# A change to a kernel

A Trainium2 kernel in Tile for eight cores. Each change is traced through the code before it is run; then its result is given, and at the end why.

## The inputs

From the reference program:

~~~python
D_MODEL = 1024
BATCH = 1
SEQ = 1024
DEPTH = 2
CTX_LEN = 256
GRID_W = 64
HEAD_DIM = 64
AXIS_DIM = HEAD_DIM // 2
ATTN_WIDTH = D_MODEL // 2
N_Q_HEADS = ATTN_WIDTH // HEAD_DIM
N_KV_HEADS = N_Q_HEADS // 4
KV_WIDTH = N_KV_HEADS * HEAD_DIM
FOURIER_WIDTH = D_MODEL // 4
FOURIER_GROUP = 64
N_FOURIER_GROUPS = FOURIER_WIDTH // FOURIER_GROUP
GMLP_WIDTH = D_MODEL // 4
GMLP_HEAD = 64
N_GMLP_HEADS = GMLP_WIDTH // GMLP_HEAD
CHUNK = 128
Q_BLOCK = 128
MIX_WIDTH = ATTN_WIDTH + FOURIER_WIDTH + GMLP_WIDTH
IN_WIDTH = ATTN_WIDTH + 2 * KV_WIDTH + FOURIER_WIDTH + 2 * GMLP_WIDTH
SPLITS = [ATTN_WIDTH, ATTN_WIDTH + KV_WIDTH, ATTN_WIDTH + 2 * KV_WIDTH,
          ATTN_WIDTH + 2 * KV_WIDTH + FOURIER_WIDTH,
          ATTN_WIDTH + 2 * KV_WIDTH + FOURIER_WIDTH + GMLP_WIDTH]
D_FF = 4 * D_MODEL
ROPE_THETA = 10000.0
EPS = 1e-6
kernel_name = 'hybrid_fourier_gmlp_gqa_prefix_dit'
_drawn_inputs = setup_float32
def setup_float32(seed: int = 0) -> dict:
    key = jax.random.key(0)
    ks = jax.random.split(key, 17)
    f32 = jnp.float32
    n = lambda k, s: jax.random.normal(k, s, dtype=f32)
    return {
        'x': n(ks[0], (BATCH, SEQ, D_MODEL)),
        'c': n(ks[1], (BATCH, D_MODEL)),
        'ctx': n(ks[2], (BATCH, CTX_LEN, D_MODEL)),
        'c_ctx': n(ks[3], (D_MODEL,)),
        'w_ada': n(ks[4], (DEPTH, D_MODEL, 6 * D_MODEL)) * (0.5 * D_MODEL ** -0.5),
        'b_ada': n(ks[5], (DEPTH, 6 * D_MODEL)) * 0.01,
        'norm1_g': 1.0 + 0.02 * n(ks[6], (DEPTH, D_MODEL)),
        'norm2_g': 1.0 + 0.02 * n(ks[7], (DEPTH, D_MODEL)),
        'w_in': n(ks[8], (DEPTH, D_MODEL, IN_WIDTH)) * D_MODEL ** -0.5,
        'q_norm_g': 1.0 + 0.02 * n(ks[9], (DEPTH, HEAD_DIM)),
        'k_norm_g': 1.0 + 0.02 * n(ks[10], (DEPTH, HEAD_DIM)),
        'gmlp_v_g': 1.0 + 0.02 * n(ks[11], (DEPTH, GMLP_WIDTH)),
        'w_spatial': n(ks[12], (DEPTH, N_GMLP_HEADS, CHUNK, CHUNK)) * CHUNK ** -0.5,
        'b_spatial': n(ks[13], (DEPTH, N_GMLP_HEADS, CHUNK)) * 0.02,
        'w_out': n(ks[14], (DEPTH, MIX_WIDTH, D_MODEL)) * MIX_WIDTH ** -0.5,
        'w_mlp1': n(ks[15], (DEPTH, D_MODEL, D_FF)) * D_MODEL ** -0.5,
        'w_mlp2': n(ks[16], (DEPTH, D_FF, D_MODEL)) * D_FF ** -0.5,
    }
def setup_float32(seed=0):
    import zlib
    import numpy as np
    out = dict(_drawn_inputs(seed))
    spreads = {}
    factors = {'ctx': 8.0,
     'c_ctx': 2.922,
     'b_ada': 2.698,
     'norm1_g': 8.0,
     'norm2_g': 4.478,
     'q_norm_g': 8.0,
     'k_norm_g': 8.0,
     'gmlp_v_g': 8.0,
     'b_spatial': 8.0}
    for name, (base, spread) in spreads.items():
        noise = np.random.default_rng([zlib.crc32(name.encode()), seed]).standard_normal(out[name].shape)
        drawn = base * np.exp(spread * noise) if base else spread * noise
        out[name] = __import__('jax').numpy.asarray(drawn.astype(out[name].dtype))
    for name, factor in factors.items():
        out[name] = (out[name] * factor).astype(out[name].dtype)
    return out
def setup_inputs():
    return {k: jnp.asarray(v).astype(jnp.bfloat16) for k, v in setup_float32(0).items()}
~~~

## The kernel

This version passes the check below. Parts that the changes do not touch are left out, as marked.

~~~python
import math
import ml_dtypes
import numpy as np
import concourse.bass as bass
import concourse.tile as tile
from concourse import mybir
BF = mybir.dt.bfloat16
F32 = mybir.dt.float32
ACT = mybir.ActivationFunctionType
ALU = mybir.AluOpType
AX = mybir.AxisListType
EPS = 1e-6
GROUPS = [list(range(8))]
P = 128
NT = 160
CORES = ("core_a", "core_b", "hbm")
def input_shard_spec():
    return {
        "x": (None, CORES, None),
        "ctx": (None, CORES, None),
        "c": (None, CORES),
        "c_ctx": (CORES,),
        "w_ada": (None, CORES, None),
    }
def _bf(a):
    return np.ascontiguousarray(np.asarray(a, dtype=np.float64)).astype(ml_dtypes.bfloat16)
# ... lines 27 to 70 left out
def _rope_consts():
    out = np.zeros((8, 128, 256), np.float32)
    inv = 10000.0 ** (-np.arange(0, 32, 2, dtype=np.float64) / 32)
    for r in range(8):
        t = r * 128 + np.arange(128)
        ar = inv[:, None] * (t // 64)[None, :]
        ac = inv[:, None] * (t % 64)[None, :]
        ang = np.concatenate([ar, ar, ac, ac], axis=0)
        out[r, :, :128] = np.tile(np.cos(ang), (2, 1))
        out[r, :, 128:] = np.tile(np.sin(ang), (2, 1))
    return out
VF = 386
CV, CF, CG = 0, 130, 386
CPAY = 642
def kernel(tc, ins, outs):
# ... lines 86 to 92 left out
    ET = mybir.EngineType
    with ExitStack() as es:
# ... lines 95 to 100 left out
        def ps(dtype=F32):
            return psum.tile([P, 512 if dtype == F32 else 1024], dtype, name="ps")
        def after(dma, other):
            tc.add_manual_dep(
                dma.ins, other.ins.name,
                mybir.DependencyInfo(mybir.DependencyClass.Sync, mybir.DependencyReason.DATA), reason="pace")
        def load(dst, src, gate=None, eng=None):
            d = (eng or nc.sync).dma_start(out=dst, in_=src)
            if gate is not None:
                after(d, gate)
            return d
        def exp_tables():
            nc.scalar.preload_act_table_set("natural_log_exp_and_others")
        def warm(n):
            t = ps()
            for _ in range(n):
                nc.tensor.matmul(t[:, 0:512], cst[:, 0:128], cst[:, 0:512], start=True, stop=True)
        exp_tables()
        cs = const.tile([P, 2], BF, name="cs")
        load(cs[:, 0:1], ins["c"].rearrange("o p -> p o"))
        load(cs[:, 1:2], ins["c_ctx"].rearrange("(p o) -> p o", o=1), eng=nc.scalar)
        w_ada = ins["w_ada"]
        ada_t = [wpool.tile([P, 6144], BF, name="w16") for _ in range(2)]
        cst = const.tile([P, 768], BF, name="cst")
# ... lines 125 to 128 left out
        xn = tmp.tile([P, 1024], BF, name="nsq", bufs=1)
        cn = tmp.tile([32, 1024], BF, name="relu", bufs=2)
        load(xn[:], ins["x"][0])
        prm = const.tile([P, 128], BF, name="prm")
# ... lines 133 to 136 left out
        def win_src(l):
            return ins["w_in"][l].rearrange("(kc p) f -> p kc f", p=P)
        win = {0: wpool.tile([P, 8, 1536], BF, name="win", bufs=1)}
        prm2 = const.tile([16, 128], BF, name="prm2")
        eps = const.tile([P, 1], F32, name="eps")
# ... lines 142 to 148 left out
        ce = const.tile([P, 2], F32, name="ce")
        sil = const.tile([P, 4], BF, name="sil")
        cmin = const.tile([P, 2], F32, name="cmin")
        nc.vector.tensor_scalar(cmin[:], cs[:], -1.0, 80.0, ALU.mult, ALU.min)
        nc.scalar.activation(ce[:], cmin[:], ACT.Exp)
        nc.vector.tensor_scalar_add(ce[:], ce[:], 1.0)
# ... lines 155 to 158 left out
        KK = [const.tile([P, 8, NT], BF, name=f"KK{g}") for g in range(2)]
        nc.gpsimd.memset(KK[0][64:128], 1.0)
        nc.vector.memset(KK[1][0:64], 0.0)
        nc.gpsimd.memset(KK[1][0:1], 1.0)
        qa = [const.tile([P, 4, 128], BF, name=f"qa{g}") for g in range(2)]
        qc = [const.tile([P, 4, 32], BF, name=f"qc{g}") for g in range(2)]
        nc.vector.memset(qc[0][64:128], 0.0)
        nc.vector.memset(qc[1][0:64], 0.0)
        half = [slice(0, 64), slice(64, 128)]
        mrow = [64, 0]
        nc.vector.memset(qa[0][64:128], 0.0)
        nc.vector.memset(qa[1][0:64], 0.0)
        pay = const.tile([P, VF], BF, name="pay")
        nc.vector.memset(pay[:, 64:65], 1.0)
        nc.vector.memset(pay[:, 129:130], 1.0)
        cpays = []
        for l in range(2):
            cp = const.tile([P, CPAY if l == 0 else 130], BF, name=f"cpay{l}")[96:128, :]
            nc.vector.memset(cp[:, 64:65], 1.0)
            nc.vector.memset(cp[:, 129:130], 1.0)
            cpays.append(cp)
        def ada_partial(dst, l, lo, hi):
            t = ps()
            for gc in range(lo, hi):
                nc.tensor.matmul(t[:, (gc - lo) * 4:(gc - lo) * 4 + 4], ada_t[l][:, gc * 128:(gc + 1) * 128], sil[:], start=True, stop=True)
            tv = t[:, 0:(hi - lo) * 4].rearrange("p (m s c) -> p m s c", s=2, c=2)
            dv = dst.rearrange("p (m c) -> p m c", c=2)
            nc.vector.tensor_copy(dv, tv[:, :, 0, :])
            nc.vector.tensor_tensor(dv, dv, tv[:, :, 1, :], ALU.add)
        def gather(pairs, pattern, **sizes):
            trig = []
            with tc.collective(replica_groups=GROUPS, shared_outs=[d for d, _ in pairs], sems=len(pairs)) as cc:
                incs = []
                for (dst, src), sem in zip(pairs, cc.sems):
                    incs.append(cc.remote_dma_broadcast_einops(dst, src, remote_sem=sem, repeat=pattern, sizes=sizes or None))
                    trig.append(cc.last_trigger)
                for (dst, src), sem, inc in zip(pairs, cc.sems, incs):
                    cc.wait_inc(sem, inc, acquire=[dst])
            return trig
        mod = [const.tile([P, 48, 2], F32, name=f"mod{l}") for l in range(2)]
        scl = [[const.tile([P, 8, 2], F32, name=f"scl{l}{w}") for w in range(2)] for l in range(2)]
        def finish_mod(l, lo, hi, g, eng=nc.vector):
            red = tmp.tile([P, 96], F32, name="red")
            n = (hi - lo) * 2
            if eng is nc.vector:
                eng.tensor_reduce(red[:, 0:n], g.rearrange("p r m -> p m r"), AX.X, ALU.add)
            else:
                eng.tensor_tensor(g[:, 0:4, :], g[:, 0:4, :], g[:, 4:8, :], ALU.add)
                eng.tensor_tensor(g[:, 0:2, :], g[:, 0:2, :], g[:, 2:4, :], ALU.add)
                eng.tensor_tensor(red[:, 0:n], g[:, 0, :], g[:, 1, :], ALU.add)
            eng.tensor_tensor(
                mod[l][:, lo:hi, :], red[:, 0:n].rearrange("p (m c) -> p m c", c=2),
                pc[:, l * 48 + lo:l * 48 + hi].unsqueeze(2).to_broadcast([P, hi - lo, 2]), ALU.add)
        def finish_scale(l, w):
            m = 1 if w == 0 else 4
            nc.vector.scalar_tensor_tensor(
                scl[l][w][:], mod[l][:, m * 8:m * 8 + 8, :], 1.0,
                pc[:, 96 + w * 16 + l * 8:104 + w * 16 + l * 8].unsqueeze(2).to_broadcast([P, 8, 2]), ALU.add, ALU.mult)
        class Norm:
            def __init__(self, l, w, n):
                self.l, self.w, self.n = l, w, n
                self.sq = tmp.tile([P, 8, NT], BF, name="nsq", bufs=1)
                self.t = ps()
                self.done = 0
            def square(self, a, b):
                n = self.n
                nc.scalar.activation(self.sq[:, a:b, 0:n], xT[:, a:b, 0:n], ACT.Square)
            def sums(self, upto):
                n = self.n
                for kc in range(self.done, upto):
                    nc.tensor.matmul(self.t[:, 0:n], ones, self.sq[:, kc, 0:n], start=kc == 0, stop=kc == 7, skip_group_check=True)
                self.done = upto
            def rstd(self):
                n = self.n
                self.rs = tmp.tile([P, NT], F32, name="nrs", bufs=1)
                nc.scalar.activation(self.rs[:, 0:n], self.t[:, 0:n], ACT.Ln, bias=eps[:], scale=1.0 / 1024)
                nc.scalar.activation(self.rs[:, 0:n], self.rs[:, 0:n], ACT.Exp, scale=-0.5)
                self.xr = tmp.tile([P, 8, NT], F32, name="nxr", bufs=1)
                self.h = tmp.tile([P, 8, NT], BF, name="h", bufs=1)
            def scaled(self, kc):
                n = self.n
                nc.vector.tensor_tensor(self.xr[:, kc, 0:n], xT[:, kc, 0:n], self.rs[:, 0:n], ALU.mult)
            def out(self, kc, dve=(0, 3, 6)):
                l, w, n, h, xr = self.l, self.w, self.n, self.h, self.xr
                sh = 0 if w == 0 else 3
                s0, b0 = scl[l][w][:, kc, 0:1], mod[l][:, sh * 8 + kc, 0:1]
                if kc in dve:
                    nc.vector.tensor_scalar(h[:, kc, 0:128], xr[:, kc, 0:128], s0, b0, ALU.mult, ALU.add)
                else:
                    nc.scalar.activation(h[:, kc, 0:128], xr[:, kc, 0:128], ACT.Identity, bias=b0, scale=s0)
                if n > 128:
                    nc.gpsimd.tensor_scalar(
                        h[:, kc, 128:NT], xr[:, kc, 128:NT], scl[l][w][:, kc, 1:2],
                        mod[l][:, sh * 8 + kc, 1:2], ALU.mult, ALU.add)
            def finish(self, dve=(0, 3, 6)):
                for kc in range(8):
                    self.scaled(kc)
                    if kc:
                        self.out(kc - 1, dve)
                self.out(7, dve)
        h0 = tmp.tile([P, 8, NT], BF, name="h", bufs=1)
        pa = const.tile([P, 32], F32, name="pa")
        pag = const.tile([P, 8, 32], F32, name="pag")
# ... lines 262 to 266 left out
        xT = act.tile([P, 8, NT], F32, name="xT")
        ssq = const.tile([P, 2], F32, name="ssq")
        rst = const.tile([P, 2], F32, name="rst")
        nc.gpsimd.memset(ssq[:], 1024.0)
        junk = tmp.tile([P, 1024], F32, name="nxr", bufs=1)
        nc.scalar.activation(junk[:], xn[:], ACT.Square, accum_out=ssq[:, 0:1])
        junc = tmp.tile([32, 1024], BF, name="qn", bufs=1)
        nc.vector.tensor_tensor_reduce(junc[:], cn[:], cn[:], 1.0, 0.0, ALU.mult, ALU.add, accum_out=ssq[0:32, 1:2])
        for a, b in ((0, 1), (1, 2)):
            nc.scalar.activation(rst[:, a:b], ssq[:, a:b], ACT.Ln, bias=eps[:], scale=1.0 / 1024)
            nc.scalar.activation(rst[:, a:b], rst[:, a:b], ACT.Exp, scale=-0.5)
        dg2 = const.tile([P, 2, 128], BF, name="dg2")
        dgc = const.tile([32, 2, 32], BF, name="dgc")
        def diag(d, i, rs):
            nc.vector.tensor_scalar_mul(d[:, 0, :], i, rs)
            nc.vector.scalar_tensor_tensor(d[:, 1, :], i, rs, d[:, 0, :], ALU.mult, ALU.subtract)
        diag(dg2, ident, rst[:, 0:1])
        diag(dgc, cst[0:32, 0:32], rst[0:32, 1:2])
# ... lines 285 to 299 left out
        rope = const.tile([P, 256], F32, name="rope")
        load(rope[:], rop_d[bass.ds(pid, 1)].rearrange("o p f -> (o p) f"), gate0)
        qnat = wpool.tile([P, 8, 512], BF, name="w16")
# ... lines 303 to 306 left out
        vgb = const.tile([P, 2, 256], BF, name="vgb")
        wsn = const.tile([P, 8, 128], BF, name="wsn")
        cor = const.tile([P, 2464], BF, name="cor")
# ... lines 310 to 313 left out
        pc = const.tile([P, 128], F32, name="pc")
        pc2 = const.tile([P, 16], F32, name="pc2")
        nc.tensor.transpose(prm_t[:, 0:128], prm[:], ident)
        nc.vector.tensor_copy(pc[:], prm_t[:, 0:128])
        finish_mod(0, 0, 16, pag[:])
        finish_scale(0, 0)
        for kc in range(2):
            for i in range(2):
                nc.tensor.matmul(xh[kc % 2][:, 0:128], xn[:, kc * 128:(kc + 1) * 128], dg2[:, i, :], start=i == 0, stop=i == 1, skip_group_check=True)
        for kc in range(8):
            for i in range(2):
                nc.tensor.matmul(xhc[:, kc * 32:kc * 32 + 32], cn[:, kc * 128:(kc + 1) * 128], dgc[:, i, :], start=i == 0, stop=i == 1, skip_group_check=True)
        for kc in range(2, 8):
            for i in range(2):
                nc.tensor.matmul(xh[kc % 2][:, kc // 2 * 128:kc // 2 * 128 + 128], xn[:, kc * 128:(kc + 1) * 128], dg2[:, i, :], start=i == 0, stop=i == 1, skip_group_check=True)
        hcf = tmp.tile([P, 8, 32], F32, name="q1", bufs=1)
        xcv = xhc[:, 0:256].rearrange("p (k t) -> p k t", k=8)
        for i in range(4):
            if i == 0:
                nc.vector.tensor_tensor(hcf[:], xcv, scl[0][0][:, :, 1:2].to_broadcast([P, 8, 32]), ALU.mult)
                nc.gpsimd.tensor_tensor(h0[:, :, 128:NT], hcf[:], mod[0][:, 0:8, 1:2].to_broadcast([P, 8, 32]), ALU.add)
            for kc in (2 * i, 2 * i + 1):
                s0, b0, src = scl[0][0][:, kc, 0:1], mod[0][:, kc, 0:1], xh[kc % 2][:, kc // 2 * 128:kc // 2 * 128 + 128]
                if kc % 2 == 0:
                    nc.vector.tensor_scalar(h0[:, kc, 0:128], src, s0, b0, ALU.mult, ALU.add)
                else:
                    nc.scalar.activation(h0[:, kc, 0:128], src, ACT.Identity, bias=b0, scale=s0)
        nc.vector.tensor_copy(xT[:, 0:8, 0:128], tx[:, 0:1024].rearrange("p (k t) -> p k t", k=8))
        nc.scalar.copy(xT[:, :, 128:160], tcx[:, 0:256].rearrange("p (k t) -> p k t", k=8))
        def q_cols(q, copy):
            for g in range(2):
                copy(
                    win[0][:, q * 4:q * 4 + 4, 0:512].rearrange("p k (j g d) -> p k j g d", j=4, g=2)[:, :, :, g, :],
                    qnat[:, q * 4:q * 4 + 4, :].rearrange("p k (g j d) -> p k j g d", j=4, g=2)[:, :, :, g, :])
        rotf = const.tile([P, 128], F32, name="rotf")
        nc.vector.tensor_copy(rotf[:], rotm)
        t = ps(BF)
        pc2_t = t
        def finish_pc2():
            nc.tensor.transpose(pc2_t[:, 0:16], prm2[:], cst[0:16, 0:16])
            nc.vector.tensor_copy(pc2[:], pc2_t[:, 0:16])
        wsT, wsc, bst = [], [], []
        def prep_gmlp(l):
            t = ps(BF)
            for h in range(4):
                nc.tensor.transpose(t[:, h * 128:(h + 1) * 128], wsn[:, l * 4 + h, :], ident)
            w = const.tile([P, 4, 128], BF, name=f"wsT{l}")
            nc.scalar.copy(w[:], t[:, 0:512].rearrange("p (h q) -> p h q", h=4))
            wsT.append(w)
            yield
            b = const.tile([P, 4, 64], BF, name=f"bst{l}")
            nc.gpsimd.tensor_copy(b[:], pc2[:, 4 + l * 4:8 + l * 4].unsqueeze(2).to_broadcast([P, 4, 64]))
            bst.append(b)
            if l == 0:
                yield
                t = ps()
                for h in range(4):
                    nc.tensor.matmul(t[:, h * 32:(h + 1) * 32], wsn[:, h, :], ownp, start=True, stop=True)
                own = const.tile([P, 128], BF, name="wown")
                nc.scalar.copy(own[:], t[:, 0:128])
                yield
                t = ps()
                for b in range(2):
                    nc.tensor.matmul(t[:, b * 128:(b + 1) * 128], selc[:, b, :], own[:], start=True, stop=True)
                sel = const.tile([P, 2, 4, 32], BF, name="wsel")
                nc.scalar.copy(sel[:], t[:, 0:256].rearrange("p (b h i) -> p b h i", b=2, h=4))
                wsc.append(sel)
        def rstd_from(dst, src, scale):
            nc.scalar.activation(dst, src, ACT.Ln, bias=eps[0:src.shape[0], :], scale=scale)
            nc.scalar.activation(dst, dst, ACT.Exp, scale=-0.5)
        def v_gate(gv, n, l, vh, cp):
            g = tmp.tile([P, 2, 256], F32, name="vg", bufs=1)
            s = tmp.tile([P, 2, 256], F32, name="vs", bufs=1)
            q = tmp.tile([P, 8], F32, name="vr", bufs=1)
            nh = n * 4
            gf, sf = [t[:, 0:n, :].rearrange("p n f -> p (n f)") for t in (g, s)]
            nc.scalar.activation(gf, gv, ACT.Gelu_apprx_tanh)
            yield
            nc.scalar.activation(sf, gf, ACT.Square)
            nc.vector.tensor_reduce(q[:, 0:nh], sf.rearrange("p (h d) -> p h d", d=64), AX.X, ALU.add)
            nc.gpsimd.tensor_tensor(s[:, 0:n, :], g[:, 0:n, :], vgb[:, l:l + 1, :].to_broadcast([P, n, 256]), ALU.mult)
            yield
            rstd_from(q[:, 0:nh], q[:, 0:nh], 1.0 / 64)
            for i, (dst, rows) in reversed(list(enumerate(((vh, slice(0, P)), (cp, slice(96, P)))[0:n]))):
                m = P if i == 0 else 32
                nc.gpsimd.tensor_tensor(
                    dst.rearrange("p (h d) -> p h d", h=4), s[rows, i, :].rearrange("p (h d) -> p h d", h=4),
                    q[rows, i * 4:i * 4 + 4].unsqueeze(2).to_broadcast([m, 4, 64]), ALU.mult)
        def load_wout(l, gate=None):
            t = wpool.tile([P, 8, 1024], BF, name="w16")
            w = ins["w_out"][l]
            for g in range(2):
                load(t[g * 64:(g + 1) * 64, 0:4, :], w[g * 256:(g + 1) * 256, :].rearrange("(j d) c -> d j c", d=64), gate)
            load(t[:, 4:8, :], w[512:1024, :].rearrange("(k p) c -> p k c", p=P), gate)
            return t
        def load_w1(l, i, gate=None):
            t = wpool.tile([P, 8, 1024], BF, name="w16")
            s = ins["w_mlp1"][l].rearrange("(kc p) f -> p kc f", p=P)
            for q in range(2):
                load(t[:, :, q * 512:(q + 1) * 512], s[:, :, i * 1024 + q * 512:i * 1024 + (q + 1) * 512], gate)
            return t
        def load_w2(l, i):
            t = wpool.tile([P, 8, 1024], BF, name="w16")
            s = ins["w_mlp2"][l][i * 1024:(i + 1) * 1024, :].rearrange("(kc p) f -> p kc f", p=P)
            for q in range(2):
                load(t[:, q * 4:(q + 1) * 4, :], s[:, q * 4:(q + 1) * 4, :])
            return t
        wout = {}
        w1 = {0: [], 1: []}
        for l in range(2):
            ctx_q = l == 0
            nq = NT if ctx_q else P
            W = win[l]
            h = nm.h if l else h0
            if l:
                nc.gpsimd.memset(qa[0][64:128], 0.0)
                nc.gpsimd.memset(qa[1][0:64], 0.0)
            psk = ps()
            psq = [ps(), ps()]
            psv, psf = ps(), ps()
            def q_mm(hf, kc, first):
                for jj in range(2):
                    nc.tensor.matmul(
                        psq[hf][:, jj * nq:(jj + 1) * nq], W[:, kc, (hf * 2 + jj) * 128:(hf * 2 + jj + 1) * 128], h[:, kc, 0:nq],
                        start=first and jj == 0, stop=kc == 7, skip_group_check=True)
            for kc in range(8):
                nc.tensor.matmul(psk[:, 0:NT], W[:, kc, 512:640], h[:, kc, :], start=kc == 0, stop=kc == 7)
                if l == 0:
                    nc.tensor.matmul(psv[:, 0:128], h[:, kc, 0:128], W[:, kc, 640:768], start=kc == 0, stop=kc == 7)
                else:
                    q_mm(0, kc, kc == 0)
            if l == 0:
                finish_pc2()
            ksq = tmp.tile([P, NT], BF, name="ksq", bufs=1)
            nc.scalar.activation(ksq[:], psk[:, 0:NT], ACT.Square)
            qn = tmp.tile([P, 4, nq], F32, name="qn", bufs=1)
            qsq, qrs, q1 = {}, {}, {}
            qt = {}
            def js(hf):
                return slice(hf * 2, hf * 2 + 2)
            def q_sq(hf):
                qsq[hf] = tmp.tile([P, 2, nq], BF, name="qsq", bufs=1)
                nc.scalar.activation(qsq[hf][:], psq[hf][:, 0:2 * nq].rearrange("p (j t) -> p j t", j=2), ACT.Square)
            def q_blk(hf):
                qt[hf] = ps()
                nc.tensor.matmul(qt[hf][:, 0:2 * nq], blk, qsq[hf][:], start=True, stop=True)
            def q_rstd(hf):
                qrs[hf] = tmp.tile([P, 2, nq], F32, name="qrh", bufs=1)
                rstd_from(qrs[hf][:], qt[hf][:, 0:2 * nq].rearrange("p (j t) -> p j t", j=2), 1.0 / 64)
            def q_norm(hf):
                nc.vector.scalar_tensor_tensor(
                    qn[:, js(hf), :], psq[hf][:, 0:2 * nq].rearrange("p (j t) -> p j t", j=2),
                    pc2[:, l:l + 1], qrs[hf][:], ALU.mult, ALU.mult)
            def q_rot(hf):
                qt[hf] = ps()
                nc.tensor.matmul(qt[hf][:, 0:256], rotf[:], qn[:, js(hf), 0:128], start=True, stop=True)
            def q_rope1(hf):
                q1[hf] = tmp.tile([P, 2, 128], F32, name="q1", bufs=1)
                nc.vector.tensor_tensor(q1[hf][:], qn[:, js(hf), 0:128], rope[:, 0:128].unsqueeze(1).to_broadcast([P, 2, 128]), ALU.mult)
            def q_rope2(hf):
                q2 = tmp.tile([P, 2, 128], F32, name="q2", bufs=1)
                nc.vector.tensor_tensor(
                    q2[:], qt[hf][:, 0:256].rearrange("p (j t) -> p j t", j=2),
                    rope[:, 128:256].unsqueeze(1).to_broadcast([P, 2, 128]), ALU.mult)
                for g in range(2):
                    nc.vector.tensor_tensor(qa[g][half[g], js(hf)], q1[hf][half[g]], q2[half[g]], ALU.add)
            def q_copy(hf):
                for g in range(2):
                    if ctx_q:
                        nc.vector.tensor_copy(qc[g][half[g], js(hf)], qn[half[g], js(hf), 128:NT])
            def v_mm(a, b):
                for kc in range(a, b):
                    nc.tensor.matmul(psf[:, 0:256], h[:, kc, 0:128], W[:, kc, 768:1024], start=kc == 0, stop=kc == 7)
                    if l:
                        nc.tensor.matmul(psv[:, 0:128], h[:, kc, 0:128], W[:, kc, 640:768], start=kc == 0, stop=kc == 7)
            kt = ps()
            if l:
                q_sq(0)
            else:
                q_cols(0, nc.vector.tensor_copy)
            nc.tensor.matmul(kt[:, 0:NT], blk, ksq[:], start=True, stop=True)
            if l:
                v_mm(0, 2)
                q_blk(0)
            else:
                for kc in range(4):
                    q_mm(0, kc, kc == 0)
            krs = tmp.tile([P, NT], F32, name="krs", bufs=1)
            rstd_from(krs[:], kt[:, 0:NT], 1.0 / 64)
            kn = tmp.tile([P, NT], F32, name="kn", bufs=1)
            nc.vector.scalar_tensor_tensor(kn[:], psk[:, 0:NT], pc2[:, 2 + l:3 + l], krs[:], ALU.mult, ALU.mult)
            if l:
                q_rstd(0)
                v_mm(2, 5)
            else:
                q_cols(1, nc.vector.tensor_copy)
            kt = ps()
# ... lines 511 to 516 left out
            k1 = tmp.tile([P, 128], F32, name="k1", bufs=1)
            k2 = tmp.tile([P, 128], F32, name="k2", bufs=1)
            kr = tmp.tile([P, NT], BF, name="kr", bufs=1)
            nc.vector.tensor_mul(k1[:], kn[:, 0:128], rope[:, 0:128])
            nc.vector.tensor_copy(kr[:, 128:NT], kn[:, 128:NT])
            if l == 0:
# ... lines 523 to 525 left out
                v_mm(4, 8)
            else:
                v_mm(5, 8)
            nc.vector.tensor_tensor(k2[:], kt[:, 0:128], rope[:, 128:256], ALU.mult)
            nc.vector.tensor_add(kr[:, 0:128], k1[:], k2[:])
            q_norm(0)
# ... lines 532 to 534 left out
            G = act.tile([P, 8, VF], BF, name="G")
            gk0, gk1, gvf = gather(
                [(KK[0][0:64], kr[0:64]), (KK[1][64:128], kr[64:128]), (G[:], pay[:])], "R p f -> S p R f")
            if l == 0:
                load(win[0][:, :, 1024:1280], win_src(0)[:, :, 1024:1280], gk1)
                load(cor[:], cor_d[bass.ds(pid, 1)].rearrange("o p f -> (o p) f"), gvf)
                for i in range(2):
                    load(vgb[:, i, :], ins["gmlp_v_g"][i:i + 1, :].to_broadcast([P, 256]), gvf)
                load(wsn[:], ins["w_spatial"].rearrange("l h p q -> p (l h) q"), gvf)
                load(ada_t[0][:, 2048:6144], w_ada[0][:, 2048:6144], gvf)
# ... lines 545 to 547 left out
            onat = act.tile([P, 4, 2, 64], BF, name="onat")
            def s1(k):
                u, i = divmod(k, 5)
                jp, g = units[u]
                if i == 0:
                    mxs[u] = tmp.tile([P, 2, 3], F32, name="mx")
                t = ps()
                if i < 4:
                    jj, hf = divmod(i, 2)
                    nc.tensor.matmul(t[:, 0:512], qa[g][:, jp * 2 + jj, :], KK[g][:, hf * 4:hf * 4 + 4, 0:128], start=True, stop=True)
                    nc.vector.tensor_reduce(mxs[u][:, jj, hf:hf + 1], t[:, 0:512], AX.X, ALU.max)
                else:
                    for jj in range(2):
                        nc.tensor.matmul(t[:, jj * 256:jj * 256 + 256], qa[g][:, jp * 2 + jj, :], KK[g][:, :, 128:NT], start=True, stop=True)
                    nc.vector.tensor_reduce(mxs[u][:, :, 2], t[:, 0:512].rearrange("p (j k) -> p j k", j=2), AX.X, ALU.max)
                    mnbs[u] = tmp.tile([P, 2], BF, name="mnb")
                    nc.vector.tensor_reduce(mnbs[u][:], mxs[u][:], AX.X, ALU.max, negate=True)
            def pm(u):
                jp, g = units[u]
                r = mrow[g]
                t = ps()
                for jj in range(2):
                    nc.tensor.matmul(t[r:r + 1, jj * 128:(jj + 1) * 128], mnbs[u][:, jj:jj + 1], ident, start=True, stop=True)
                nc.vector.tensor_copy(qa[g][r:r + 1, jp * 2:jp * 2 + 2], t[r:r + 1, 0:256].rearrange("p (j t) -> p j t", j=2))
            cpay = cpays[l]
            ncv = 384 if ctx_q else 128
            for kc in range(8):
                q_mm(1, kc, kc == 0)
# ... lines 576 to 583 left out
            def g_mm(c, a, b):
                for kc in range(a, b):
                    nc.tensor.matmul(
                        psg[:, c * 256:(c + 1) * 256], h[:, kc, c * 32:c * 32 + 128], W[:, kc, 1280:1536],
                        start=kc == 0 and c == ncg, stop=kc == 7, skip_group_check=True)
            ncg = 1 if ctx_q else 0
            def c_mm():
                for kc in range(8):
                    nc.tensor.matmul(psc[:, 0:ncv], h[:, kc, 32:NT], W[:, kc, 640:640 + ncv], start=kc == 0, stop=kc == 7)
            def c_copy():
                for g in range(2):
                    nc.scalar.copy(cpay[:, CV + g * 65:CV + g * 65 + 64], psc[96:128, g * 64:(g + 1) * 64])
                if ctx_q:
                    nc.scalar.copy(cpay[:, CF:CF + 256], psc[96:128, 128:384])
# ... lines 598 to 609 left out
            vh = act.tile([P, 256], BF, name="vh")
            vx = v_gate(psg[:, 0:256 * (ncg + 1)], ncg + 1, l, vh[:], cpay[:, CG:CG + 256] if ctx_q else None)
            uT = act.tile([P, 2, nq], F32, name="uT" + str(l))
            psu = ps()
# ... lines 614 to 621 left out
            pm(0)
            next(vx)
            nc.scalar.activation(uT[:], psu[:, 0:2 * nq].rearrange("p (m t) -> p m t", m=2), ACT.Gelu_apprx_tanh)
            exp_tables()
            next(vx)
            list(vx)
            kcx = act.tile([P, 2, 2, 8, 16], BF, name="kcx")
            for g in range(2):
                nc.gpsimd.tensor_copy(kcx[:, g], KK[g][:, :, 128:NT].rearrange("p r (b a) -> p b r a", b=2))
            Gc = act.tile([P, 2, CPAY if ctx_q else 130], BF, name="Gc" + str(l))
            (gctx,) = gather([(Gc[:], cpay[:])], "R (b a) f -> S (R a) b f", b=2, a=16)
            if l == 0:
                wout[0] = load_wout(0, gctx)
            else:
                w1[1] = [load_w1(1, i, gctx) for i in range(4)]
            mix = act.tile([P, 8, nq], BF, name="mix" + str(l))
            def gmlp_x(hp):
                t = ps()
                for hh in range(2):
                    hd = hp * 2 + hh
                    nc.tensor.matmul(t[hh * 64:hh * 64 + 64, 0:128], vh[:, hd * 64:hd * 64 + 64], wsT[l][:, hd, :], start=True, stop=False, skip_group_check=True)
                nc.tensor.matmul(t[:, 0:128], bst[l][:].rearrange("p h d -> p (h d)")[:, hp * 128:hp * 128 + 128], ident, start=False, stop=True, skip_group_check=True)
                nc.vector.tensor_tensor(mix[:, 6 + hp, 0:128], uT[:, hp, 0:128], t[:, 0:128], ALU.mult)
            def gmlp_c(hp):
                t = ps()
                for hh in range(2):
                    hd = hp * 2 + hh
                    for b in range(2):
                        nc.tensor.matmul(t[hh * 64:hh * 64 + 64, 0:32], Gc[:, b, CG + hd * 64:CG + hd * 64 + 64], wsc[0][:, b, hd, :], start=b == 0, stop=False, skip_group_check=True)
                nc.tensor.matmul(t[:, 0:32], bst[l][:].rearrange("p h d -> p (h d)")[:, hp * 128:hp * 128 + 128], ownp, start=False, stop=True, skip_group_check=True)
                nc.vector.tensor_tensor(mix[:, 6 + hp, 128:NT], uT[:, hp, 128:NT], t[:, 0:32], ALU.mult)
            uv = tmp.tile([P, 2, 2, 128], BF, name="uv", bufs=1)
            uvc = tmp.tile([P, 2, 2, 32], BF, name="uvc", bufs=1)
            def four_seq(cc):
                t = ps()
                for r in range(8):
                    nc.tensor.matmul(t[:, 0:256], G[:, r, 130 + cc * 128:130 + cc * 128 + 128], dft[:, r, :], start=r == 0, stop=r == 7)
                nc.scalar.copy(uv[:, cc], t[:, 0:256].rearrange("p (t n) -> p t n", t=2))
            def four_seq_c():
                t = ps()
                for cc in range(2):
                    for b in range(2):
                        nc.tensor.matmul(t[:, cc * 64:cc * 64 + 64], Gc[:, b, CF + cc * 128:CF + cc * 128 + 128], dftc[:, b, :], start=b == 0, stop=b == 1)
                nc.scalar.copy(uvc[:], t[:, 0:128].rearrange("p (c t n) -> p c t n", c=2, t=2))
            def four_chan():
                py = ps()
                for cc in range(2):
                    nc.tensor.matmul(py[:, cc * 128:cc * 128 + 128], cdm, uv[:, cc, 0, :], start=True, stop=False)
                    nc.tensor.matmul(py[:, cc * 128:cc * 128 + 128], sdm, uv[:, cc, 1, :], start=False, stop=True)
                nc.scalar.copy(mix[:, 4:6, 0:128], py[:, 0:256].rearrange("p (m t) -> p m t", m=2))
            def four_chan_c():
                py = ps()
                for cc in range(2):
                    nc.tensor.matmul(py[:, cc * 32:cc * 32 + 32], cdm, uvc[:, cc, 0, :], start=True, stop=False)
                    nc.tensor.matmul(py[:, cc * 32:cc * 32 + 32], sdm, uvc[:, cc, 1, :], start=False, stop=True)
                nc.scalar.copy(mix[:, 4:6, 128:NT], py[:, 0:64].rearrange("p (m t) -> p m t", m=2))
            def ada_rest(part):
                if part == 0:
                    cx["pa2"] = const.tile([P, 160], F32, name="pa2")
                pa2 = cx["pa2"]
                if part < 2:
                    ada_partial(pa2[:, part * 32:part * 32 + 32], 0, 16 + part * 16, 32 + part * 16)
                else:
                    i = part - 2
                    ada_partial(pa2[:, 64 + i * 32:96 + i * 32], 1, i * 16, i * 16 + 16)
                if part < 4:
                    return
                modg = tmp.tile([P, 8, 160], F32, name="nxr", bufs=1)
                (gm,) = gather([(modg[:], pa2[:])], "R p f -> S p R f")
                w1[0] += [load_w1(0, i, gm) for i in range(4)]
                finish_mod(0, 16, 48, modg[:, :, 0:64], nc.gpsimd)
                finish_mod(1, 0, 48, modg[:, :, 64:160], nc.gpsimd)
                finish_scale(0, 1)
                finish_scale(1, 0)
                finish_scale(1, 1)
            def key_chunk(g, c):
                if c < 8:
                    return KK[g][:, c, 0:128], G[:, c, g * 65:g * 65 + 65]
                b = c - 8
                return kcx[:, g, b].rearrange("p r a -> p (r a)"), Gc[:, b, CV + g * 65:CV + g * 65 + 65]
            def s2(k):
                u, i = divmod(k, 5)
                jp, g = units[u]
                t = ps()
                for cc in range(2):
                    nc.tensor.matmul(t[:, cc * 256:cc * 256 + 256], key_chunk(g, i * 2 + cc)[0], qa[g][:, jp * 2:jp * 2 + 2, :], start=True, stop=True)
                pts[k] = tmp.tile([P, 2, 2, 128], BF, name="pt", bufs=3)
                nc.scalar.activation(pts[k][:], t[:, 0:512].rearrange("p (c j t) -> p c j t", c=2, j=2), ACT.Exp, scale=0.125)
            def pv(k):
                u, i = divmod(k, 5)
                jp, g = units[u]
                if i == 0:
                    pos[u] = ps()
                for cc in range(2):
                    rhs = key_chunk(g, i * 2 + cc)[1]
                    for jj in range(2):
                        nc.tensor.matmul(
                            pos[u][:, jj * 65:(jj + 1) * 65], pts[k][:, cc, jj, :], rhs,
                            start=(i == 0 and cc == 0 and jj == 0), stop=(i == 4 and cc == 1), skip_group_check=True)
                if i == 4:
                    pov = pos[u][:, 0:130].rearrange("p (j d) -> p j d", j=2)
                    rec = tmp.tile([P, 2, 1], F32, name="rec")
                    nc.vector.reciprocal(rec[:], pov[:, :, 64:65])
                    nc.vector.tensor_tensor(onat[:, jp * 2:jp * 2 + 2, g, :], pov[:, :, 0:64], rec[:].to_broadcast([P, 2, 64]), ALU.mult)
            def o_transpose(jp):
                t = ps(BF)
                for jj in range(2):
                    nc.tensor.transpose(t[:, jj * 128:(jj + 1) * 128], onat[:, jp * 2 + jj].rearrange("p g d -> p (g d)"), ident)
                nc.vector.tensor_copy(mix[:, jp * 2:jp * 2 + 2, 0:128], t[:, 0:256].rearrange("p (j t) -> p j t", j=2))
            cx = {}
            def c_max():
                cmb = tmp.tile([P, 2], BF, name="cmb", bufs=1)
                for g in range(2):
                    t = ps()
                    nc.tensor.matmul(t[:, 0:256], qc[g][:].rearrange("p j t -> p (j t)"), KK[g][:, :, 128:NT], start=True, stop=True)
                    nc.vector.tensor_reduce(cmb[:, g:g + 1], t[:, 0:256], AX.X, ALU.max, negate=True)
                cx["cmb"] = cmb
            def c_pm():
                for g in range(2):
                    r = mrow[g]
                    t = ps()
                    nc.tensor.matmul(t[r:r + 1, 0:128], cx["cmb"][:, g:g + 1], ident, start=True, stop=True)
                    nc.vector.tensor_copy(qc[g][r:r + 1].rearrange("p j t -> p (j t)"), t[r:r + 1, 0:128])
            def c_s2():
                t = ps()
                for g in range(2):
                    for b in range(2):
                        nc.tensor.matmul(
                            t[:, g * 256 + b * 128:g * 256 + (b + 1) * 128], kcx[:, g, b].rearrange("p r a -> p (r a)"),
                            qc[g][:].rearrange("p j t -> p (j t)"), start=True, stop=True)
                cx["pt"] = tmp.tile([P, 2, 2, 128], BF, name="ptc", bufs=1)
                nc.scalar.activation(cx["pt"][:], t[:, 0:512].rearrange("p (g b t) -> p g b t", g=2, b=2), ACT.Exp, scale=0.125)
            def c_pv():
                po = ps()
                for g in range(2):
                    for b in range(2):
                        nc.tensor.matmul(po[:, g * 65:(g + 1) * 65], cx["pt"][:, g, b, :], Gc[:, b, CV + g * 65:CV + g * 65 + 65], start=b == 0, stop=b == 1)
                pov = po[:, 0:130].rearrange("p (g d) -> p g d", g=2)
                rec = tmp.tile([P, 2, 1], F32, name="recc", bufs=1)
                onc = tmp.tile([P, 2, 64], BF, name="onc", bufs=1)
                nc.vector.reciprocal(rec[:], pov[:, :, 64:65])
                nc.vector.tensor_tensor(onc[:], pov[:, :, 0:64], rec[:].to_broadcast([P, 2, 64]), ALU.mult)
                cx["on"] = onc
            def c_transpose():
                t = ps(BF)
                nc.tensor.transpose(t[:, 0:128], cx["on"][:].rearrange("p g d -> p (g d)"), ident)
                nc.vector.tensor_copy(mix[:, 0:4, 128:NT], t[:, 0:128].rearrange("p (j t) -> p j t", j=4))
            fill = {0: [lambda: four_seq(1)], 1: [four_chan], 4: [lambda: gmlp_x(0)], 5: [lambda: gmlp_x(1)],
                    14: [lambda: o_transpose(0)]}
            if ctx_q:
                fill.update({
                    6: [lambda: gmlp_c(0)], 7: [lambda: gmlp_c(1)], 8: [four_seq_c], 10: [four_chan_c],
                    9: [c_max], 12: [c_pm], 13: [c_s2], 15: [c_pv], 17: [c_transpose],
                })
            else:
                fin = wpool.tile([P, 12288], BF, name="win", bufs=1)
                w2f = fin[:, 0:8192].rearrange("p (k f) -> p k f", k=8)
                for q in range(2):
                    load(w2f[:, q * 4:q * 4 + 4, :], ins["w_mlp2"][1][q * 512:(q + 1) * 512, :].rearrange("(kc p) f -> p kc f", p=P))
                xg = fin[:, 8192:12288].bitcast(F32)
                xnat, gnat = xg[:, 0:1024], xg[:, 1024:2048]
                identf = const.tile([P, 128], F32, name="identf")
                nc.vector.tensor_copy(identf[:], ident)
                onesf = const.tile([P, 128], F32, name="onesf")
                nc.vector.memset(onesf[:], 1.0)
                def gate_nat(hf):
                    t = ps()
                    for m4 in range(4):
                        dg = tmp.tile([P, 128], F32, name="dg", bufs=2)
                        nc.vector.tensor_scalar_mul(dg[:], identf[:], mod[1][:, 40 + hf * 4 + m4, 0:1])
                        nc.tensor.matmul(t[:, m4 * 128:(m4 + 1) * 128], onesf[:], dg[:], start=True, stop=True)
                    nc.vector.tensor_copy(gnat[:, hf * 512:(hf + 1) * 512], t[:, 0:512])
                fill.update({15: [lambda: gate_nat(0)], 17: [lambda: gate_nat(1)]})
            LEAD = 7
            if l == 0:
                list(prep_gmlp(0))
                for k, p in ((5, 0), (6, 1), (7, 2), (8, 3), (9, 4)):
                    fill.setdefault(k, []).append(lambda p=p: ada_rest(p))
            s1(5)
            q_rope1(1)
            four_seq(0)
            s1(6)
            q_rope2(1)
            q_copy(1)
            for k in range(20):
                if k % 5 == 4 and k < 19:
                    pm(k // 5 + 1)
                s2(k)
                if k + LEAD < 20:
                    s1(k + LEAD)
                if k:
                    pv(k - 1)
                for f in fill.get(k, ()):
                    f()
            if l == 0:
                w2 = [load_w2(0, i) for i in range(4)]
                win[1] = wpool.tile([P, 8, 1536], BF, name="win", bufs=1)
                for g in range(2):
                    for j in range(4):
                        load(win[1][:, :, j * 128 + g * 64: j * 128 + g * 64 + 64],
                             win_src(1)[:, :, g * 256 + j * 64: g * 256 + j * 64 + 64])
                for c0 in (512, 1024):
                    load(win[1][:, :, c0:c0 + 512], win_src(1)[:, :, c0:c0 + 512])
                wout[1] = load_wout(1)
            else:
                w2 = [w2f] + [load_w2(1, i) for i in range(1, 4)]
            banks = [(0, 1, 2), (3, 4, 5), (6,), (7,)]
            acc = [ps() for _ in banks]
            pv(19)
            for bi, ms in enumerate(banks):
                for i, kc in enumerate((4, 5, 6, 7)):
                    for c, m in enumerate(ms):
                        nc.tensor.matmul(
                            acc[bi][:, c * nq:(c + 1) * nq], wout[l][:, kc, m * 128:(m + 1) * 128], mix[:, kc, :],
                            start=(i == 0 and c == 0), stop=False, skip_group_check=True)
                if bi == 0:
                    o_transpose(1)
            def add_gated(m, t, col, gate):
                for c, (a, b) in enumerate(((0, 128), (128, NT))):
                    if b <= nq:
                        nc.vector.scalar_tensor_tensor(
                            xT[:, m, a:b], t[:, col + a:col + b], mod[l][:, gate * 8 + m, c:c + 1], xT[:, m, a:b], ALU.mult, ALU.add)
            nm = Norm(l, 1, nq)
            prev = None
            for bi, ms in enumerate(banks):
# ... lines 847 to 851 left out
                for c, m in enumerate(ms):
                    add_gated(m, acc[bi], c * nq, 2)
                    nm.square(m, m + 1)
                if prev is not None and bi >= 2:
                    nm.sums(prev)
                prev = ms[0]
            nm.sums(8)
            xts = []
            if l == 1:
                for hf in range(2):
                    t = ps()
                    for m4 in range(4):
                        nc.tensor.transpose(t[:, m4 * 128:(m4 + 1) * 128], xT[:, hf * 4 + m4, 0:128], identf[:])
                    xts.append(t)
            warm(3 if l else 5)
            nm.rstd()
            nm.finish()
            h2 = nm.h
            h1 = act.tile([P, 32, nq], BF, name="h1")
            per = 3 if ctx_q else 4
            def w1_out(t, m0, mn):
                r = tmp.tile([P, 512], F32, name="relu", bufs=2)
                nc.scalar.activation(r[:, 0:mn * nq], t[:, 0:mn * nq], ACT.Relu)
                nc.vector.tensor_mul(h1[:, m0:m0 + mn, :].rearrange("p m t -> p (m t)"), r[:, 0:mn * nq], r[:, 0:mn * nq])
            for m0 in range(0, 32, per):
                mn = min(per, 32 - m0)
                t = ps()
                if m0 == 0:
                    for kc in range(8):
                        for m in range(mn):
                            nc.tensor.matmul(
                                t[:, m * nq:(m + 1) * nq], w1[l][0][:, kc, m * 128:(m + 1) * 128], h2[:, kc, 0:nq],
                                start=(kc == 0 and m == 0), stop=kc == 7, skip_group_check=True)
                else:
                    for m in range(m0, m0 + mn):
                        for kc in range(8):
                            nc.tensor.matmul(t[:, (m - m0) * nq:(m - m0 + 1) * nq], w1[l][m // 8][:, kc, (m % 8) * 128:(m % 8 + 1) * 128], h2[:, kc, 0:nq], start=kc == 0, stop=kc == 7)
                w1_out(t, m0, mn)
                if l == 1 and m0 in (per, 3 * per):
                    hf = 0 if m0 == per else 1
                    nc.scalar.copy(xnat[:, hf * 512:(hf + 1) * 512], xts[hf][:, 0:512])
            if l == 0:
                list(prep_gmlp(1))
                acc = [ps() for _ in banks]
                for k in range(24):
# ... lines 897 to 903 left out
                for bi, ms in enumerate(banks):
# ... lines 905 to 909 left out
                    for c, m in enumerate(ms):
                        add_gated(m, acc[bi], c * nq, 5)
                        nm.square(m, m + 1)
                    if prev is not None:
                        nm.sums(prev)
                    prev = ms[0]
# ... lines 916 to 919 left out
            else:
                NP = 4
                ogs = wpool.tile([P, NP, 8, 1024 // NP], BF, name="w16")
                w = 1024 // NP
                for hf in range(NP):
# ... lines 925 to 928 left out
                    y = tmp.tile([P, w], F32, name="y", bufs=1)
                    nc.vector.tensor_tensor(y[:], t[:, 0:w], gnat[:, s], ALU.mult)
                    yo = act.tile([P, w], BF, name=f"yo{hf}")
                    nc.vector.tensor_tensor(yo[:], y[:], xnat[:, s], ALU.add)
                    og = ogs[:, hf]
                    gather([(og, yo[:])], "R p f -> S p R f")
                    nc.sync.dma_start(out=out[0, :, s].rearrange("(r p) f -> p r f", p=P), in_=og)
~~~

## The check

Each version is built for the chip and then run in the instruction-level simulator with its race detector on. The run must end, and the outputs must be finite and agree with the reference within bounds. A version can fail by a data race, a semaphore race, a deadlock, NaN or inf, wrong values, a read of memory that it has not written, or a refusal by the build. The simulator fills memory that was never written with NaN and refuses most reads of bytes that still belong to an earlier tile. Tile gives a tile its slot at its first write; tiles of one tag take their slots in the order in which the code first writes them, while other ready work may be reordered; a deadlock over slots is found when the kernel is built. The race detector takes semaphore waits and drains, with what follows from them, as order. Queue order serves between TensorE's matmuls and transposes, except in the row-tile case below; on another engine it does not order a compute instruction's write after an earlier compute instruction's read, whatever the distance. It also counts as data races, when nothing orders them, two engines on one PSUM bank and 32-partition quadrant, reads included; two matmuls from different row tiles of one tiling mode into one bank and quadrant; and two Pool instructions in which different Q7 cores both read or both write the same 16 partitions, the cores being counted from each operand's start partition. A wait on an engine's compute instruction covers its earlier compute instructions. Most reads of SBUF or PSUM bytes last written under another tensor's name are refused, padding included.

## Change 1, to the kernel above

~~~diff
--- before.py
+++ after.py
@@ -209,9 +209,9 @@
             eng.tensor_tensor(
                 mod[l][:, lo:hi, :], red[:, 0:n].rearrange("p (m c) -> p m c", c=2),
                 pc[:, l * 48 + lo:l * 48 + hi].unsqueeze(2).to_broadcast([P, hi - lo, 2]), ALU.add)
-        def finish_scale(l, w):
+        def finish_scale(l, w, eng=nc.vector):
             m = 1 if w == 0 else 4
-            nc.vector.scalar_tensor_tensor(
+            eng.scalar_tensor_tensor(
                 scl[l][w][:], mod[l][:, m * 8:m * 8 + 8, :], 1.0,
                 pc[:, 96 + w * 16 + l * 8:104 + w * 16 + l * 8].unsqueeze(2).to_broadcast([P, 8, 2]), ALU.add, ALU.mult)
         class Norm:
@@ -365,7 +365,6 @@
             nc.gpsimd.tensor_copy(b[:], pc2[:, 4 + l * 4:8 + l * 4].unsqueeze(2).to_broadcast([P, 4, 64]))
             bst.append(b)
             if l == 0:
-                yield
                 t = ps()
                 for h in range(4):
                     nc.tensor.matmul(t[:, h * 32:(h + 1) * 32], wsn[:, h, :], ownp, start=True, stop=True)
@@ -691,9 +690,9 @@
                 w1[0] += [load_w1(0, i, gm) for i in range(4)]
                 finish_mod(0, 16, 48, modg[:, :, 0:64], nc.gpsimd)
                 finish_mod(1, 0, 48, modg[:, :, 64:160], nc.gpsimd)
-                finish_scale(0, 1)
-                finish_scale(1, 0)
-                finish_scale(1, 1)
+                finish_scale(0, 1, nc.gpsimd)
+                finish_scale(1, 0, nc.gpsimd)
+                finish_scale(1, 1, nc.gpsimd)
             def key_chunk(g, c):
                 if c < 8:
                     return KK[g][:, c, 0:128], G[:, c, g * 65:g * 65 + 65]
@@ -794,7 +793,9 @@
                 fill.update({15: [lambda: gate_nat(0)], 17: [lambda: gate_nat(1)]})
             LEAD = 7
             if l == 0:
-                list(prep_gmlp(0))
+                prep = prep_gmlp(0)
+                for k in (1, 2, 3):
+                    fill.setdefault(k, []).append(lambda: next(prep, 0))
                 for k, p in ((5, 0), (6, 1), (7, 2), (8, 3), (9, 4)):
                     fill.setdefault(k, []).append(lambda p=p: ada_rest(p))
             s1(5)
~~~

### Trace

1. The hunks in order.
 - `finish_scale(l, w, eng=nc.vector)`: an engine parameter. The instruction writes `scl[l][w]`, [128, 8, 2] F32, from `mod[l]` and `pc`.
 - `prep_gmlp`: the `yield` just after `if l == 0:` is removed. It lies between the `bst` copy and the `wown` matmuls.
 - `ada_rest`: three `finish_scale` calls go to `nc.gpsimd`.
 - The layer-0 block: `list(prep_gmlp(0))` becomes a generator `prep`, advanced by lambdas appended to `fill[1]`, `fill[2]`, `fill[3]`. It touches PSUM tag `ps` and const tiles `wsT0`, `bst0`, `wown`, `wsel`.

2. Operands of the moved instruction, for `finish_scale(0, 1, nc.gpsimd)`. With w=1, m=4: in0 is `mod[0][:, 32:40, :]`, the scalar is the immediate 1.0, and in1 is `pc[:, 112:120]` unsqueezed and broadcast to [128, 8, 2]. For (1, 0): `mod[1][:, 8:16, :]` and `pc[:, 104:112]`. For (1, 1): `mod[1][:, 32:40, :]` and `pc[:, 120:128]`. All stay within 48 and 128 columns. `mod`, `scl` and `pc` come from `const`; `pc` is copied out of PSUM by `nc.vector.tensor_copy(pc[:], prm_t[:, 0:128])`, so Pool reads the SBUF copy. The Trainium skill's PSUM page bars GpSimd from PSUM, and none of these operands is there. Start partition is 0 and the count 128 everywhere. The broadcast is a step-0 read of the same sort as the `pc` operand that `finish_mod` already sends through `eng.tensor_tensor` on Pool. Whether Pool accepts `scalar_tensor_tensor` is not stated by the Trainium skill; it is an ordinary two-operator elementwise instruction on F32 with an immediate, close to `nc.gpsimd.tensor_scalar(..., ALU.mult, ALU.add)` and `tensor_tensor` joined. Some risk of a refusal remains here.

3. Is the read of `mod` ordered after its write on Pool? `finish_mod(0, 16, 48, ..., nc.gpsimd)` writes `mod[0][:, 16:48]`, and `finish_mod(1, 0, 48, ...)` writes all 48 columns of `mod[1]`. The GPSIMD page of the Trainium skill warns that consecutive Pool instructions are no barrier between Q7 cores. Here core k reads partitions 16k to 16k+15, the same ones it wrote, as every operand starts at partition 0. Besides, `mod` is a tracked tile, so the read-after-write gets its dependency from the framework. Columns 32:40 of `mod[0]` fall in 16:48; columns 8:16 and 32:40 of `mod[1]` fall in 0:48. Each read is covered by a prior write.

4. Do the readers of `scl` still see it? `Norm.out` reads `scl[l][w][:, kc, 0:1]` on `nc.vector` or `nc.scalar`, and `[:, kc, 1:2]` on `nc.gpsimd`. Formerly the producer was Vector, now it is Pool; the tile is the same, so the waits are generated from the new producer. `scl[0][0]` keeps the default `nc.vector` by `finish_scale(0, 0)`. Nothing else writes `scl[0][1]`, `scl[1][0]` or `scl[1][1]`, so no write-after-read arises.

5. Could the Pool queue lock up? The three instructions follow `finish_mod`, which already waits for the `modg` gather on Pool. They depend only on that and on `pc`, an early tile. They add no wait on anything later, so the queue drains as soon as the gather arrives. The `pa2` partials that feed this gather come from TensorE and Vector, not from a later Pool instruction.

6. Generator steps by hand for l=0. First `next`: four transposes into a `ps(BF)` tile, copy into `wsT0`, append, stop at the first `yield`. Second `next`: `bst0` on Pool, append, then with the `yield` gone, four matmuls into a `ps()` tile at columns 0:128, copy to `wown`, stop at the remaining inner `yield`. Third `next`: two matmuls with `selc`, 256 columns, copy to `wsel`, `wsc.append(sel)`, and the end; `next(prep, 0)` swallows the StopIteration. Three calls finish three segments. With the removed `yield` kept there would have been four segments, so the removal matches the three slots. `list(prep_gmlp(1))` after layer 0's `w1` matmuls halts nowhere and appends index 1 of `wsT` and `bst`; it runs after index 0 exists.

7. Are the three lists reached in time? `fill` holds 0, 1, 4, 5, 14, plus 6, 7, 8, 10, 9, 12, 13, 15, 17 for layer 0. `fill[1]` becomes `[four_chan, next]`; 2 and 3 are new. The loop calls `for f in fill.get(k, ())` at k=1, 2, 3. At k=4 `gmlp_x(0)` reads `wsT[0]` and `bst[0]`, appended at k=1 and k=2. At k=5 `gmlp_x(1)` does likewise. At k=6 and 7 `gmlp_c` reads `wsc[0]`, appended at k=3. So no IndexError and no unwritten read. The lambda does not use `k`, and `prep` is not rebound before k=3. Layer 1 makes a fresh `fill`.

8. The sources of `prep`: `wsn` is loaded by `load(wsn[:], ...)` before the loop, `pc2` is copied by `finish_pc2()` in the projection, and `ident` is used earlier. `ownp` and `selc` are defined in lines left out, but were read earlier in program order before the change, so moving the reads later cannot put them ahead of their writer.

9. PSUM slots in the loop. Trip k=1 takes in order the tiles of `s2(1)`, `s1(8)`, `pos[0]` (pv(0)), `four_chan`'s, then prep's. Trip 2: `s2(2)`, `s1(9)`, prep's. Trip 3: `s2(3)`, `s1(10)`, prep's. Only `pos[0]` lives over trips, until `pv(4)` at k=5. Does any prep tile wait on a later `ps` tile? Its single reader is a ScalarE copy; the third's matmul needs `wown`, copied in trip 2. `pv(1)` to `pv(4)` need `pts`, whose `s2` tiles are written after prep's but do not hold it. Each prep tile frees by itself, so no cycle closes. The bank count lies in left-out lines, yet at most one long tile is held, fewer than the four `acc` tiles later on.

10. ScalarE copies among the `Exp` calls: the Trainium skill's ScalarE page puts copy in every table set, so `exp_tables()` stays valid. TensorE writes and the ScalarE read of each prep bank are serialized as one tile.

11. Weighing. Nothing found breaks order, shape or contents. The riskiest new access is the Pool read of `mod[1]` straight after its Pool write, closed by the tracked tile and equal partition ranges; the step count of `prep` is closed by three segments against three calls. The remaining doubt is a refusal of `scalar_tensor_tensor` on Pool. The forecast is a pass.

Verdict before the run: it passes the check (chance of passing: 85 in 100).

### Result

The version was refused by the build.

~~~text
ValueError: I-928: Engine Pool is invalid for TensorScalarPtr instruction. Must be DVE. A scalar_tensor_tensor runs only on the Vector engine (DVE), and the compiler refuses the program. Use nc.vector.scalar_tensor_tensor
~~~

## Trying a fix

Step 2 left open what the build now refuses: I-928 rejects Engine Pool for `scalar_tensor_tensor`, issued by `eng.scalar_tensor_tensor` for the three `nc.gpsimd` calls. On Pool, `mod` times `pc` followed by adding `pc` gives the same scale through `tensor_tensor`, which `finish_mod` already issues there; Vector keeps its fused instruction.

~~~diff
--- before.py
+++ after.py
@@ -212,7 +212,10 @@
         def finish_scale(l, w, eng=nc.vector):
             m = 1 if w == 0 else 4
-            eng.scalar_tensor_tensor(
-                scl[l][w][:], mod[l][:, m * 8:m * 8 + 8, :], 1.0,
-                pc[:, 96 + w * 16 + l * 8:104 + w * 16 + l * 8].unsqueeze(2).to_broadcast([P, 8, 2]), ALU.add, ALU.mult)
+            gb = pc[:, 96 + w * 16 + l * 8:104 + w * 16 + l * 8].unsqueeze(2).to_broadcast([P, 8, 2])
+            if eng is nc.vector:
+                eng.scalar_tensor_tensor(scl[l][w][:], mod[l][:, m * 8:m * 8 + 8, :], 1.0, gb, ALU.add, ALU.mult)
+            else:
+                eng.tensor_tensor(scl[l][w][:], mod[l][:, m * 8:m * 8 + 8, :], gb, ALU.mult)
+                eng.tensor_tensor(scl[l][w][:], scl[l][w][:], gb, ALU.add)
         class Norm:
             def __init__(self, l, w, n):
~~~

The three Pool calls now issue only `tensor_tensor` on F32, with a broadcast `pc` operand as in `finish_mod`, so I-928 has no instruction left to refuse. The second reads and rewrites `scl` in place from partition 0, so each Q7 core keeps its own partitions and Tile orders the pair. Rounding moves only by F32 amounts and no tile is added. The staggered `prep` steps have not run yet and are the remaining risk, a small one. Chance of passing: 90 in 100.

The patched version passed the check.

The run confirms both the Pool form and, in the same version, the `prep` steps in `fill[1]` to `fill[3]`; it does not test them apart, and the patched version was not run on a chip. The patch cures the fault and adds no order beyond what its second instruction needs. It gives up the single fused instruction per Pool call for two. No other printed `scalar_tensor_tensor` goes to Pool.

## Why change 1 failed

The deciding rule comes from the build's message: a `scalar_tensor_tensor` runs only on the Vector engine. The shapes, the SBUF operands and the immediate 1.0 are not what it objects to, and any one of the three moved calls is enough. Before the change the fixed `nc.vector` in `finish_scale` protected them.

On a chip. The build refuses this version, so no program exists and nothing reaches a chip.

The trace in hindsight. Step 2 went wrong. It reached the exact question, left "Some risk of a refusal", and weighed that risk only by likeness: "close to `nc.gpsimd.tensor_scalar(..., ALU.mult, ALU.add)` and `tensor_tensor` joined". That two separate instructions are legal on Pool does not show that the fused one is. Step 11 carried it as a remaining doubt but still forecast a pass.

The printed code gave a warning, though not the rule: every printed `scalar_tensor_tensor` in the passing kernel is on `nc.vector` (`diag`, `q_norm`, `kn`, `add_gated`, `finish_scale`), while Pool is given `tensor_tensor`, `tensor_scalar`, `tensor_copy` and `memset`. `finish_mod` even has a separate branch for Pool, replacing `tensor_reduce` by `tensor_tensor` adds.

Step 8 holds although the definitions of `ownp` and `selc` are not printed: the passing kernel read both before the loop, so their writers come before the later reads as well. Step 9 is wrong in a detail: by its own order `s2(1)` takes its tile before any prep tile and `s2(2)` before the second, so the `s2` tiles behind `pv(1)` to `pv(4)` are not all written after prep's. Its conclusion does not rest on that, since each prep tile waits only for its own ScalarE copy. The generator count in step 6, three segments for three calls, is right, and the patched version keeps that scheduling.

To carry over. When a change moves an instruction to another engine, check that very instruction on that engine, not its parts or relatives: `scalar_tensor_tensor` is Vector-only, and the patched version computes the same scale on Pool with two `tensor_tensor` instructions, a multiply and an add.
